# A change to a kernel

A Trainium2 kernel in Tile. Each change is traced through the code before it is run; then its result is given, and at the end why.

## The inputs

From the reference program:

~~~python
D_MODEL = 1024
BATCH = 1
SEQ = 256
DEPTH = 2
CHUNK = 64
N_A_LAYERS = max(1, DEPTH // 2)
N_B_LAYERS = DEPTH - N_A_LAYERS
GLA_HEADS = 4
GLA_DK = D_MODEL // 2 // GLA_HEADS
GLA_DV = D_MODEL // GLA_HEADS
GLA_GATE_RANK = 16
GLA_GATE_TAU = 16.0
GLA_HK = GLA_HEADS * GLA_DK
GLA_HV = GLA_HEADS * GLA_DV
GLA_IN = 2 * GLA_HK + 2 * GLA_HV + GLA_GATE_RANK
DIFF_HEADS = 8
DIFF_DH = D_MODEL // (2 * DIFF_HEADS)
DIFF_DV = 2 * DIFF_DH
DIFF_QK = DIFF_HEADS * DIFF_DH
Q_BLOCK = 128
REL_BUCKETS = 32
REL_MAX_DIST = 128
MOE_GROUPS = 4
MOE_EXPERTS_PER_GROUP = 4
MOE_EXPERTS = MOE_GROUPS * MOE_EXPERTS_PER_GROUP
MOE_TOPK = 2
MOE_FF = D_MODEL // 2
DEEPNORM_ALPHA = (2.0 * DEPTH) ** 0.25
DEEPNORM_BETA = (8.0 * DEPTH) ** -0.25
LN_EPS = 1e-5
NEG_INF = -1e30
D_CONV = 256
CONV_GROUPS = 4
CONV_WIDTH = 3
D_GMLP = 256
GMLP_HEADS = 4
GMLP_HEAD_DIM = D_GMLP // GMLP_HEADS
GMLP_CHUNK = 128
HEAD_DIM = 64
NSA_HEADS = 8
NSA_KV_HEADS = 2
NSA_GROUP = NSA_HEADS // NSA_KV_HEADS
def setup_inputs(seed=0):
    out = dict(first_inputs(seed))
    for name, value in second_inputs(seed + 1).items():
        if name != "x":
            out[name + "_2"] = value
    return out
def setup_inputs(seed=0):
    import zlib
    import numpy as np
    out = dict(_drawn_inputs(seed))
    spreads = {}
    factors = {'b_lam_k1': 8.0, 'b_lam_q2': 8.0, 'b_g_sub': 3.939, 'ck_b1_2': 2.935}
    for name, (base, spread) in spreads.items():
        noise = np.random.default_rng([zlib.crc32(name.encode()), seed]).standard_normal(out[name].shape)
        drawn = base * np.exp(spread * noise) if base else spread * noise
        out[name] = jnp.asarray(drawn.astype(out[name].dtype))
    for name, factor in factors.items():
        out[name] = (out[name] * factor).astype(out[name].dtype)
    return out
~~~

## The kernel

This version passes the check below. Parts that the changes do not touch are left out, as marked.

~~~python
import math
from contextlib import ExitStack
import concourse.bass as bass
import concourse.tile as tile
from concourse import mybir
from concourse.masks import make_identity
from concourse._compat import with_exitstack
F32 = mybir.dt.float32
F32R = mybir.dt.float32r
I32 = mybir.dt.int32
AF = mybir.ActivationFunctionType
ALU = mybir.AluOpType
AX = mybir.AxisListType.X
PSUM = bass.MemoryType.PSUM
DRAM = bass.MemoryType.DRAM
P = 128
T = 256
D = 1024
NK = D // P
# ... lines 20 to 23 left out
UNIT = 2048
HL = 4
RAW = 5
# ... lines 27 to 36 left out
def block_kernel(ctx: ExitStack, tc: tile.TileContext, A: dict, out: bass.AP, stop=None, cap=CAP):
    nc = tc.nc
    V, S, G, PE = nc.vector, nc.scalar, nc.gpsimd, nc.tensor
    def pool(stack, **kw):
        return stack.enter_context(tc.tile_pool(**kw))
    def phase_pool(stack, name, bufs=1):
        return pool(stack, name=name, bufs=bufs, reuse_waits="tile")
    const = pool(ctx, name="const", bufs=1)
    stream = pool(ctx, name="stream", bufs=1)
    base = pool(ctx, name="base", bufs=1)
    tiny = pool(ctx, name="tiny", bufs=2)
# ... lines 48 to 50 left out
    def nm(s):
        uid[0] += 1
        return f"{s}_{uid[0]}"
    def ps(tag):
        return psum.tile([P, 512], F32, tag=tag, name=nm(tag), bufs=4 if tag == "acc" else 2)
    next_unit = [0]
    behind = []
    def unit():
        u = next_unit[0]
        next_unit[0] += 1
        if u == 0:
            r = first
        else:
            r = stream.tile([P, UNIT], F32, tag="raw", name=f"raw{u}", bufs=RAW)
            nc.sync.dma_start(r, A["wts"][u])
        hi = stream.tile([P, UNIT], F32R, tag="hi", name=f"hi{u}", bufs=HL)
        lo = stream.tile([P, UNIT], F32R, tag="lo", name=f"lo{u}", bufs=HL)
        for c in range(2):
            s = slice(c * UNIT // 2, (c + 1) * UNIT // 2)
            for ins in split(hi[:, s], lo[:, s], r[:, s]):
                queue_behind(ins)
        return hi, lo
# ... lines 73 to 79 left out
        PE.matmul(o, lh, rh, start=start, stop=False)
        PE.matmul(o, lh, rl, start=False, stop=False)
        PE.matmul(o, ll, rh, start=False, stop=stop)
# ... lines 83 to 86 left out
    x32 = base.tile([P, NK, T], F32, tag="x32", name="x32_0")
    first = stream.tile([P, UNIT], F32, tag="raw", name="raw0", bufs=RAW)
# ... lines 89 to 91 left out
    ident = const.tile([P, P], F32, name="ident")
# ... lines 93 to 103 left out
    V.tensor_scalar(upper, jp, 0.0, None, op0=ALU.is_gt)
# ... lines 105 to 107 left out
    V.tensor_scalar(lower64, jp, 0.0, None, op0=ALU.is_lt)
# ... lines 109 to 114 left out
    V.tensor_scalar(mask_ge, jp, 0.0, None, op0=ALU.is_ge)
# ... lines 116 to 119 left out
    for qb in range(2):
# ... lines 121 to 123 left out
    V.tensor_scalar(cmp_neg, cmp_end, 0.0, NEG, op0=ALU.is_gt, op1=ALU.mult)
    cmp_01 = const.tile([P, 2, 15], F32, name="cmp_01")
    V.tensor_scalar(cmp_01, cmp_end, 0.0, None, op0=ALU.is_le)
# ... lines 127 to 139 left out
    def new_pair():
        return (base.tile([P, NK, T], F32R, tag="xh", name=nm("xh")),
                base.tile([P, NK, T], F32R, tag="xl", name=nm("xl")))
# ... lines 143 to 149 left out
    class LN:
        def __init__(self, gb, accs=None, scale=1.0):
# ... lines 152 to 181 left out
        def transposed(self, tb, r, put):
            for q in range(2):
                pt = ps("acc")
# ... lines 185 to 203 left out
    def mm_B(o, x, u, cb, tb=None):
# ... lines 205 to 217 left out
    def out_proj(y, us, tb, accs):
        ts_ = slice(tb * P, tb * P + P)
        for n, (wh, wl) in enumerate(us):
            for kb in range(2):
                k = n * 2 + kb
                for h in range(2):
                    s = slice(kb * 1024 + h * 512, kb * 1024 + h * 512 + 512)
                    mm3(accs[h], y[0][:, k, ts_], y[1][:, k, ts_], wh[:, s], wl[:, s], k == 0, k == NK - 1)
    def rows_to_T(r, y, tb, k0, nk, tags):
        for q in range(0, nk, 4):
            n = min(4, nk - q)
            pt = ps(tags[(q // 4) % len(tags)])
            for i in range(n):
                PE.transpose(pt[:, i * P:(i + 1) * P], r[:, (q + i) * P:(q + i + 1) * P], ident)
            sl = (slice(None), slice(k0 + q, k0 + q + n), slice(tb * P, tb * P + P))
            split(y[0][sl], y[1][sl], pt[:, :n * P].rearrange("p (a b) -> p a b", a=n))
    def gla():
        with ExitStack() as st:
# ... lines 236 to 238 left out
            for q in range(4):
                sl = (slice(None), slice(q * 2, q * 2 + 2), slice(None))
                split(x[0][sl], x[1][sl], x32[sl])
            wlr = c.tile([P, NK, 16], F32, name="wlr")
# ... lines 243 to 249 left out
            us = [unit(), unit()]
            pk = [ps("acc"), ps("acc")]
# ... lines 252 to 254 left out
            pl = ps("ma")
            for k in range(NK):
                PE.matmul(pl[:16, :T], wlr[:, k, :], x32[:, k, :], start=k == 0, stop=k == NK - 1)
            S.copy(lrT[0:16, :], pl[:16, :T])
            v = c.tile([P, 2, D], F32, name="v")
            def values(h):
                us = [unit(), unit()]
                po = [ps("ma"), ps("mb")]
# ... lines 263 to 265 left out
                for tb in range(2):
                    S.copy(v[:, tb, h * 512:(h + 1) * 512], po[tb])
            la = c.tile([P, 2, 512], F32, name="la")
            kd = c.tile([P, 2, 512], F32, name="kd")
            y = c.tile([P, 2, D], F32, name="y")
            zs = y[:, 0, :].rearrange("p (a b) -> p a b", a=2)
            t = y[:, 1, :].rearrange("p (a b) -> p a b", a=2)
            for tb in range(2):
                z = ps("acc")
# ... lines 275 to 278 left out
            S.activation(t, t, AF.Exp, scale=-1.0)
            S.activation(t, t, AF.Ln, bias=1.0)
            for tb in range(2):
                V.scalar_tensor_tensor(la[:, tb, :], zs[:, tb, :], 0.0, t[:, tb, :], op0=ALU.min, op1=ALU.subtract)
            for tb in range(2):
                after = ps("acc")
                PE.matmul(after, lower64, la[:, tb, :], start=True, stop=True)
                S.activation(kd[:, tb, :], after, AF.Exp, scale=1.0 / 16.0)
                V.tensor_tensor(kd[:, tb, :], pk[tb], kd[:, tb, :], op=ALU.mult)
            dec = c.tile([P, 4, 4], F32, name="dec")
            pd = ps("acc")
# ... lines 290 to 293 left out
            S.activation(dec.rearrange("p a b -> p (a b)"), pd[:, :16], AF.Exp, scale=1.0 / 16.0)
# ... lines 295 to 298 left out
            for i in range(2):
                u = unit()
                for cb in range(2):
                    o = ps(("ma", "mb")[cb])
                    mm_B(o, x, u, cb)
                    S.mul(qT[:, i * 2 + cb, :], o[:, :T], 128.0 ** -0.5)
# ... lines 305 to 308 left out
            gn = c.tile([P, D], F32, name="gn")
            row_bcast(S, gn, A["a_g_norm"], 0, D)
            gb = load_gb()
            bias_part(1)
            sg = c.tile([P, 2, D], F32, name="sg")
            ur = [unit() for _ in range(4)]
            prev = None
            po = {}
            def norm(tb):
                ss = tiny.tile([P, 4], F32, tag="ss", name=nm("ss"))
                rs = tiny.tile([P, 4], F32, tag="rs4", name=nm("rs4"))
                for h in range(4):
                    sl = slice((h % 2) * 256, (h % 2) * 256 + 256)
                    scr = w.tile([P, 256], F32, tag="scr", name=nm("scr"))
                    S.activation(scr, po[tb][h // 2][:, sl], AF.Square, scale=1.0 / 16.0, accum_out=ss[:, h:h + 1])
                rsqrt(rs, ss, 4)
                V.tensor_tensor(sg[:, tb, :], sg[:, tb, :], gn, op=ALU.mult)
                for h in range(4):
                    sl = slice((h % 2) * 256, (h % 2) * 256 + 256)
                    V.scalar_tensor_tensor(y[:, tb, h * 256:(h + 1) * 256], po[tb][h // 2][:, sl], rs[:, h:h + 1],
                                           sg[:, tb, h * 256:(h + 1) * 256], op0=ALU.mult, op1=ALU.mult)
            for ch in range(4):
                tb, half = divmod(ch, 2)
                pt = slice(half * 64, half * 64 + 64)
                if half == 0:
                    po[tb] = [ps("acc"), ps("acc")]
                cur = w.tile([P, 4, 256], F32, tag="state", name=nm("state"))
                for hp in range(2):
                    pkv = ps(("ma", "mb")[hp])
                    for i in range(2):
                        h = hp * 2 + i
                        PE.matmul(pkv[:, i * 256:(i + 1) * 256], kd[pt, tb, h * P:(h + 1) * P],
                                  v[pt, tb, h * 256:(h + 1) * 256], start=True, stop=True)
                    if ch == 0:
                        V.tensor_copy(cur[:, hp * 2:hp * 2 + 2, :].rearrange("p a b -> p (a b)"), pkv)
                    else:
                        for i in range(2):
                            h = hp * 2 + i
                            V.scalar_tensor_tensor(cur[:, h, :], prev[:, h, :], dec[:, h, ch:ch + 1],
                                                   pkv[:, i * 256:(i + 1) * 256], op0=ALU.mult, op1=ALU.add)
                o = ps("acc")
# ... lines 350 to 352 left out
                for h in range(4):
                    PE.matmul(po[tb][h // 2][pt, (h % 2) * 256:(h % 2) * 256 + 256],
# ... lines 355 to 358 left out
            yT = new_pair()
            us = [unit() for _ in range(4)]
            accs = []
            for tb in range(2):
                rows_to_T(y[:, tb, :], yT, tb, 0, NK, ("ma", "mb"))
                accs.append([ps("acc"), ps("acc")])
                out_proj(yT, us, tb, accs[tb])
            return LN(gb, accs), scratch, router
    def moe(layer, ln, wr, rb):
        XX = new_pair()
        xT = base.tile([P, NK, T], F32, tag="x32", name=nm("x32"))
        Xr = [[t[:, tb * 4:(tb + 1) * 4, :].rearrange("p a b -> p (a b)") for tb in range(2)] for t in XX]
        with ExitStack() as st:
# ... lines 372 to 384 left out
            def first_max(eq, val, mx):
                m = tiny.tile([P, 1], F32, tag="fm", name=nm("fm"))
                V.tensor_scalar(eq, val, mx, None, op0=ALU.is_equal)
                V.tensor_tensor(eq, eq, rev, op=ALU.mult)
                V.reduce_max(m, eq, axis=AX)
                V.tensor_scalar(eq, eq, m, None, op0=ALU.is_equal)
            routed = {}
            def route(tb):
                pl = ps("ma")
                for k in range(NK):
                    PE.matmul(pl[:, :20], xT[:, k, tb * P:(tb + 1) * P], wr[:, k, :], start=k == 0, stop=k == NK - 1)
                lg = c.tile([P, 20], F32, name=nm("lg"))
                V.tensor_tensor(lg, pl[:, :20], rb, op=ALU.add)
                gmax = c.tile([P, 1], F32, name=nm("gmax"))
                V.reduce_max(gmax, lg[:, 0:4], axis=AX)
                first_max(oh[:, tb, :], lg[:, 0:4], gmax)
                pp = ps("mb")
                for t in range(tb + 1):
                    PE.matmul(pp[:, 0:4], upper if t == tb else ones, oh[:, t, :], start=t == 0, stop=t == tb)
                V.scalar_tensor_tensor(posp[:, tb, :], pp[:, 0:4], 1.0, oh[:, tb, :], op0=ALU.add, op1=ALU.mult)
# ... lines 405 to 407 left out
            def weigh(tb):
# ... lines 409 to 414 left out
                ge, gs, es, pr, tmp = t4("ge"), t1("gs"), t4("es"), t4("pr"), c.tile([P, 4, 4], F32, name=nm("tmp"))
                V.tensor_scalar(ge, lg[:, 0:4], gmax, None, op0=ALU.subtract)
                V.tensor_tensor(tmp, lg[:, 4:20].rearrange("p (g e) -> p g e", g=4),
                                o[:, :, None].to_broadcast([P, 4, 4]), op=ALU.mult)
                V.reduce_sum(es, tmp.rearrange("p g e -> p e g"), axis=AX)
                emax, ss = t1("emax"), t1("es_s")
                V.reduce_max(emax, es, axis=AX)
                V.tensor_scalar(pr, es, emax, None, op0=ALU.subtract)
                for a, t in ((ge, gs), (pr, ss)):
                    G.tensor_tensor(a, base_e, a, op=ALU.pow)
                    V.reduce_sum(t, a, axis=AX)
                    V.reciprocal(t, t)
                V.tensor_scalar(pr, pr, ss, None, op0=ALU.mult)
                m1, m2, oh1, oh2, pr2 = t1("m1"), t1("m2"), t4("oh1"), t4("oh2"), t4("pr2")
                V.reduce_max(m1, pr, axis=AX)
                first_max(oh1, pr, m1)
                V.scalar_tensor_tensor(pr2, oh1, -2.0, pr, op0=ALU.mult, op1=ALU.add)
                V.reduce_max(m2, pr2, axis=AX)
                first_max(oh2, pr2, m2)
                V.tensor_tensor(oh1, oh1, oh2, op=ALU.add)
                V.tensor_tensor(m1, m1, m2, op=ALU.add)
                V.reciprocal(m1, m1)
                V.tensor_tensor(gs, gs, m1, op=ALU.mult)
                V.tensor_tensor(pr, pr, oh1, op=ALU.mult)
                V.tensor_scalar(pr, pr, gs, None, op0=ALU.mult)
                V.tensor_tensor(comb[:, tb], o[:, :, None].to_broadcast([P, 4, 4]),
                                pr[:, None, :].to_broadcast([P, 4, 4]), op=ALU.mult)
            def group_weights(Pg, g, tag, bank="acc"):
# ... lines 443 to 448 left out
            def group_PT(Pg, tag, bank="acc"):
                p = ps(bank)
                for tb in range(2):
                    PE.transpose(p[:, tb * P:(tb + 1) * P], Pg(tb).bitcast(F32), ident)
                PT = w.tile([P, T], F32R, tag="PT" + tag, name=nm("PT"))
                S.copy(PT, p[:, :T])
                return PT
            def gather(Pg, banks=("acc", "acc")):
                res = [w.tile([P, NK, P], F32R, tag=f"xg{i}", name=nm("xg")) for i in range(2)]
                for q in range(2):
                    for i in range(2):
# ... lines 460 to 466 left out
                        if i == 0:
                            S.copy(dst, p)
# ... lines 469 to 471 left out
            def y_parts(yacc, yh, yl):
                for h in range(2):
                    sl = slice(h * 512, (h + 1) * 512)
                    split(yh[:, sl], yl[:, sl], yacc[h])
                return yh, yl
            def y_tile():
                t = base.tile([P, 2, D], F32R, tag="x32", name=nm("yhl"))
                return t[:, 0, :], t[:, 1, :]
            def scatter(PT, yh, yl, banks=("acc", "acc")):
                res = []
                for tb in range(2):
                    res.append([ps(banks[h]) for h in range(2)])
                    for h in range(2):
                        sl = slice(h * 512, (h + 1) * 512)
# ... lines 486 to 488 left out
            def add(res):
                for tb in range(2):
                    for h in range(2):
                        sl = slice(h * 512, (h + 1) * 512)
                        V.tensor_tensor(ax[:, tb, sl], ax[:, tb, sl], res[tb][h], op=ALU.add)
            def hidden_T(h):
                p = ps("acc")
                for i in range(4):
                    PE.transpose(p[:, i * P:(i + 1) * P], h[:, i * P:(i + 1) * P], ident)
# ... lines 498 to 505 left out
            def down(e, hh, hl, PT):
                if e % 4 == 0:
                    ycur[0] = [ps("acc"), ps("acc")]
                for n in range(2):
                    dh, dl = unit()
# ... lines 511 to 513 left out
                    for fb, half in order:
                        f = n * 2 + fb
                        s = slice(fb * 1024 + half * 512, fb * 1024 + half * 512 + 512)
                        mm3(ycur[0][half], hh[:, f, :], hl[:, f, :], dh[:, s], dl[:, s],
                            e % 4 == 0 and f == 0, e % 4 == 3 and f == 3)
                if e % 4 == 3 and PT is not None:
                    add(scatter(PT, *y_parts(ycur[0], *y_tile())))
            def GU(xg, tag, us=None):
                o = ps(tag)
                for half in range(2):
                    wh, wl = us[half] if us else unit()
                    for kk in range(4):
                        k = half * 4 + kk
                        s = slice(kk * 512, kk * 512 + 512)
                        mm3(o, xg[0][:, k, :], xg[1][:, k, :], wh[:, s], wl[:, s], k == 0, k == NK - 1)
# ... lines 529 to 535 left out
            u0 = [unit(), unit()]
            for tb in range(2):
                with tc.high_priority(200):
                    r = ln.rows(tb)
                    act = ln.transposed(tb, r, lambda sl, p: S.copy(xT[sl], p))
# ... lines 541 to 550 left out
            for e in range(16):
# ... lines 552 to 554 left out
                pg_ = GU(xg, "ma", None if e else u0)
                if e == 0:
# ... lines 557 to 559 left out
                    pc = ps("acc")
                    for tb in range(2):
                        PE.matmul(pc[:, 0:4], ones, oh[:, tb, :], start=tb == 0, stop=tb == 1)
                    V.reduce_max(cnt, pc[:, 0:4], axis=AX)
# ... lines 564 to 571 left out
                pu_ = GU(xg, "mb")
# ... lines 573 to 584 left out
            with tc.If(n_max > cap):
                for g in range(4):
                    Pf = c.tile([P, 2, P], F32R, tag="Pf", name=nm("Pf"))
                    io2 = w.tile([P, P], F32, tag="h", name=nm("io2"))
                    V.tensor_scalar(io2, io, float(cap), None, op0=ALU.add)
# ... lines 590 to 592 left out
                    xg = gather(Pg, ("ma", "mb"))
                    cs = group_weights(Pg, g, "f", "ma")
                    PT = group_PT(Pg, "f", "mb")
                    x32g = c.tile([P, NK, P], F32, tag="x32g", name=nm("x32g"))
                    V.tensor_tensor(x32g, xg[0].bitcast(F32), xg[1].bitcast(F32), op=ALU.add)
                    yacc = [ps("acc"), ps("acc")]
                    for e in range(g * 4, g * 4 + 4):
                        gu = []
                        for which in range(2):
                            o = ps(("ma", "mb")[which])
                            src = (A["moe_w_gate"], A["moe_w_up"])[which]
                            for k in range(NK):
                                wt = c.tile([P, D], F32, tag="wt", name=nm("wt"))
                                nc.sync.dma_start(wt[:, :512], src[layer, e, k * P:(k + 1) * P, :])
                                PE.matmul(o, x32g[:, k, :], wt[:, :512], start=k == 0, stop=k == NK - 1)
                            gu.append(o)
# ... lines 609 to 612 left out
                        p = ps("ma")
                        for i in range(4):
                            PE.transpose(p[:, i * P:(i + 1) * P], h[:, i * P:(i + 1) * P], ident)
                        hT = w.tile([P, 4, P], F32, tag="sg", name=nm("hTf"))
                        V.tensor_copy(hT.rearrange("p a b -> p (a b)"), p)
                        for f in range(4):
                            wt = c.tile([P, D], F32, tag="wt", name=nm("wt"))
                            nc.sync.dma_start(wt, A["moe_w_down"][layer, e, f * P:(f + 1) * P, :])
                            for half in range(2):
                                PE.matmul(yacc[half], hT[:, f, :], wt[:, half * 512:(half + 1) * 512],
                                          start=e % 4 == 0 and f == 0, stop=e % 4 == 3 and f == 3)
                    t = [w.tile([P, D], F32R, tag=f"xg{i}", name=nm("yf")) for i in range(2)]
                    add(scatter(PT, *y_parts(yacc, *t), ("ma", "mb")))
            accs = scatter(pend[2], *y)
        return LN(gb, accs)
    def rel_bias():
        scratch = dram.tile([P, 8, 384], F32, name="bias_dram")
        c = base.tile([32, 2048], F32, tag="gb", name="relb")
        tab, oneh = c[:, 0:8], c[:, 512:896]
        tabb = c[:, 1024:2048].rearrange("p (h q) -> p h q", h=8)
        tc.keep_in_program_order(S.dma_start(tab, A["rel_table"]))
        S.dma_start(oneh, A["buckets"])
        V.tensor_copy(tabb, tab[:, :, None].to_broadcast([32, 8, P]))
        def part(half):
            rr = base.tile([P, 4, 384], F32, tag="x32", name=nm("rr"))
            for i in range(4):
                p = ps(("ma", "mb")[i % 2])
                PE.matmul(p[:, :384], tabb[:, half * 4 + i, :], oneh, start=True, stop=True)
                S.copy(rr[:, i, :], p[:, :384])
            S.dma_start(scratch[:, half * 4:half * 4 + 4, :], rr)
        return scratch, part
    def diff(scratch, ln):
        x, ln_step = ln_to_T(ln)
        with ExitStack() as st:
            c = phase_pool(st, "diff")
            w = phase_pool(st, "diffw", 2)
            Tb = c.tile([P, 8, 256], F32, name="Tb")
            S.dma_start(Tb, bass.AP(tensor=scratch.tensor, offset=scratch.offset + 127,
                                    ap=[[8 * 384 - 1, P], [384, 8], [1, 256]]))
            qk = [c.tile([P, 4, T], F32, name=f"qk{i}") for i in range(4)]
            wTs = c.tile([P, 8, 3, P], F32, name="wTs")
            v = c.tile([P, 2, D], F32, name="v")
            def proj_v(h, lead=None):
                us = [unit(), unit()]
                for tb in range(2):
                    if lead:
                        lead(tb)
                    o = ps("acc")
                    for half in range(2):
                        mm_A(o, x, us[half], tb, half)
                    S.copy(v[:, tb, h * 512:(h + 1) * 512], o)
            proj_v(0, ln_step)
            V.memset(Tb[0:64, :, 192:256], NEG)
            lm = c.tile([P, 4, 64], F32, name="lm")
            for i, n in enumerate(("b_lam_q1", "b_lam_k1", "b_lam_q2", "b_lam_k2")):
                row_bcast(S, lm[:, i, :], A[n], 0, 64)
            lsum = c.tile([P, 2], F32, name="lsum")
            for i in range(2):
                lsc = w.tile([P, 64], F32, tag="lsc", name=nm("lsc"))
                V.scalar_tensor_tensor(lsc, lm[:, 2 * i, :], 1.0, lm[:, 2 * i + 1, :], op0=ALU.mult, op1=ALU.mult,
                                       accum_out=lsum[:, i:i + 1])
            S.activation(lsum, lsum, AF.Exp)
            lam = c.tile([P, 1], F32, name="lam")
            V.tensor_tensor(lam, lsum[:, 0:1], lsum[:, 1:2], op=ALU.subtract)
            V.tensor_scalar(lam, lam, LAMBDA_INIT, None, op0=ALU.add)
            gsub = c.tile([P, P], F32, name="gsub")
            row_bcast(S, gsub, A["b_g_sub"], 0, P)
            V.tensor_scalar(gsub, gsub, 1.0 - LAMBDA_INIT, None, op0=ALU.mult)
            def proj_qk(i, j, cb, u):
# ... lines 682 to 730 stand in the diff
                o = ps("acc")
# ... lines 732 to 747 stand in the diff
                        PE.matmul(pos_[h // 4][:, (h % 4) * P:(h % 4 + 1) * P], wTs[:, h, qb + kb, :],
                                  v[:, kb, h * P:(h + 1) * P], start=kb == 0, stop=kb == qb)
                for hq in range(2):
                    ss = tiny.tile([P, 4], F32, tag="ss", name=nm("ss"))
                    rs = tiny.tile([P, 4], F32, tag="rs4", name=nm("rs4"))
                    for i in range(4):
                        scr = w.tile([P, P], F32, tag="scr", name=nm("scr"))
                        S.activation(scr, pos_[hq][:, i * P:(i + 1) * P], AF.Square, scale=128.0 ** -0.5,
                                     accum_out=ss[:, i:i + 1])
# ... lines 757 to 778 stand in the diff
        x, ln_step = ln_to_T(ln)
        with ExitStack() as st:
            w = phase_pool(st, "ffn", 2)
            nf = 2 * FF_PAIRS
            def h_pair(f):
                return (w.tile([P, T], F32R, tag="hh", name=nm("hh"), bufs=4),
                        w.tile([P, T], F32R, tag="hl", name=nm("hl"), bufs=4))
            def down(f, hT, dw, tb):
                fb = f % 2
                for h in range(2):
                    s = slice(fb * 1024 + h * 512, fb * 1024 + h * 512 + 512)
                    mm3(accs[tb][h], hT[0][:, tb * P:(tb + 1) * P], hT[1][:, tb * P:(tb + 1) * P],
                        dw[0][:, s], dw[1][:, s], f == 0, f == nf - 1)
            def rows_gu(ug, uu, tb):
                pg, pu = ps("ma"), ps("mb")
                mm_A(pg, x, ug, tb)
                mm_A(pu, x, uu, tb)
                sg = w.tile([P, 256], F32, tag="sg", name=nm("sg"))
                S.activation(sg, pg[:, :256], AF.Silu)
                h = w.tile([P, 256], F32, tag="h", name=nm("h"))
                V.tensor_tensor(h, pu[:, :256], sg, op=ALU.mult)
                return h
            def rows_T(h, hTs, tb, tag):
                pt = ps(tag)
                ts_ = slice(tb * P, tb * P + P)
                for fb in range(2):
                    PE.transpose(pt[:, fb * P:(fb + 1) * P], h[:, fb * P:(fb + 1) * P], ident)
                for fb in range(2):
                    split(hTs[fb][0][:, ts_], hTs[fb][1][:, ts_], pt[:, fb * P:(fb + 1) * P])
            ug, uu = unit(), unit()
            hs = []
            for tb in range(2):
                ln_step(tb)
                hs.append(rows_gu(ug, uu, tb))
            gb = load_gb()
            accs = [[ps("acc") for _ in range(2)] for _ in range(2)]
            hTs = [h_pair(0), h_pair(1)]
            dw = unit()
            for tb in range(2):
                rows_T(hs[tb], hTs, tb, ("ma", "mb")[tb])
            todo = [(fb, hTs[fb], dw) for fb in range(2)]
            for pair in range(1, FF_PAIRS - 1):
                ug, uu = unit(), unit()
                dw = None
                for fb in range(2):
                    f = pair * 2 + fb
                    pg, pu = ps("ma"), ps("mb")
                    mm_B(pg, x, ug, fb)
                    mm_B(pu, x, uu, fb)
                    sg = w.tile([P, T], F32, tag="sg", name=nm("sg"))
                    S.activation(sg, pg[:, :T], AF.Silu)
                    h = w.tile([P, T], F32, tag="h", name=nm("h"))
                    V.tensor_tensor(h, pu[:, :T], sg, op=ALU.mult)
                    hT = h_pair(f)
                    split(hT[0], hT[1], h)
                    if dw is None:
                        dw = unit()
                    todo.append((f, hT, dw))
                    while len(todo) > 1:
                        a = todo.pop(0)
                        for tb in range(2):
                            down(*a, tb)
            ug, uu = unit(), unit()
            dw = unit()
            f = nf - 2
            hTs = [h_pair(f), h_pair(f + 1)]
            for tb in range(2):
                h = rows_gu(ug, uu, tb)
                while todo:
                    a = todo.pop(0)
                    for t in range(2):
                        down(*a, t)
                rows_T(h, hTs, tb, ("ma", "mb")[tb])
                for fb in range(2):
                    down(f + fb, hTs[fb], dw, tb)
            return LN(gb, accs, 0.5)
    def mixer(l, ln):
        x, ln_step = ln_to_T(ln)
        with ExitStack() as st:
# ... lines 858 to 860 left out
            for i in range(2):
                w1.append(base.tile([P, 16, P], F32, tag=("x32", "gb")[i], name=nm("w1")))
# ... lines 863 to 866 left out
            wgl = c.tile([P, NK, 24], F32, name="wgl")
            S.dma_start(wgl, A["gate_w"][l])
            glw2 = c.tile([P, 2, NK, P], F32R, tag="early", name="glw")
# ... lines 870 to 884 left out
            uv, ug = unit(), unit()
            for tb in range(2):
                ln_step(tb)
                o = ps("ma")
                mm_A(o, x, uv, tb)
                S.copy(vv[:, tb, :], o[:, :256])
                o = ps("mb")
# ... lines 892 to 894 left out
            uc = unit()
            kxs = []
            for i in range(2):
                o = ps(("ma", "mb")[i])
                mm_B(o, x, uc, i)
                kx = w.tile([P, 16, 31], F32, tag="pr", name=nm("kx"), bufs=4)
                for par in range(2):
                    for g in range(2):
# ... lines 903 to 905 left out
                        S.copy(d[:, 8:16, :], s[:, :, 1:16])
                V.tensor_copy(kx[:, :, 30:31], pcol[:, i * 16:(i + 1) * 16][:, :, None])
                kxs.append(kx)
            uT = c.tile([P, 2, T], F32, name="uT")
            kT = c.tile([P, 2, T], F32, name="kT")
            uu = unit()
            for i in range(2):
                o = ps("acc")
                mm_B(o, x, uu, i)
                S.activation(uT[:, i, :], o[:, :T], AF.Gelu_apprx_tanh)
            uk = unit()
            for cb in range(2):
                o = ps("acc")
                mm_B(o, x, uk, cb)
                S.copy(kT[:, cb, :], o[:, :T])
            hc = []
            for i in range(2):
                p = ps(("ma", "mb")[i])
                for lp in range(16):
                    PE.matmul(p[:, :31], w1[i][:, lp, :], kxs[i][:, lp, :], start=lp == 0, stop=lp == 15)
                b1 = tiny.tile([P, 1], F32, tag="b1", name=nm("b1"))
                V.tensor_tensor(b1, p[:, 30:31], pcol[:, 32 + i:33 + i], op=ALU.add)
                hci = c.tile([P, 30], F32, name=f"hc{i}")
                S.activation(hci, p[:, :30], AF.Gelu_apprx_tanh, bias=b1)
                hc.append(hci)
            gt = c.tile([P, 2, 8, 3], F32, name="gt")
            p = ps("acc")
            for k in range(NK):
                mm3(p[:, :T], glw[0][:, k, :], glw[1][:, k, :], x[0][:, k, :], x[1][:, k, :], k == 0, k == NK - 1)
            gT = c.tile([32, T], F32, name="gT")
            S.activation(gT, p[0:32, :T], AF.Tanh, scale=0.5)
            p = ps("acc")
            for tb in range(2):
                PE.transpose(p[:, tb * 32:(tb + 1) * 32], gT[:, tb * P:(tb + 1) * P], ident[0:32, 0:32])
            V.tensor_scalar(gt.rearrange("p t h b -> p t (h b)"),
                            p[:, :64].rearrange("p (t e) -> p t e", t=2)[:, :, 0:24], 0.5, 0.5,
                            op0=ALU.mult, op1=ALU.add)
            for tb in range(2):
                bst = tiny.tile([P, 6], F32, tag="bst1", name=nm("bst1"))
                mv = tiny.tile([P, 2], F32, tag="mv", name=nm("mv"))
                rs = tiny.tile([P, 1], F32, tag="rstd", name=nm("rstd"))
# ... lines 947 to 949 left out
                V.scalar_tensor_tensor(vg[:, tb, :], vg[:, tb, :], mv[:, 0:1], gmb[:, 0, :],
                                       op0=ALU.subtract, op1=ALU.mult)
                V.scalar_tensor_tensor(vg[:, tb, :], vg[:, tb, :], rs, gmb[:, 1, :], op0=ALU.mult, op1=ALU.add)
            kcT = c.tile([P, 15], F32, name="kcT")
            p = ps("ma")
# ... lines 955 to 959 left out
            p = ps("mb")
# ... lines 961 to 967 left out
            for i in range(2):
                u = unit()
                for cb in range(2):
                    o = ps("acc")
                    mm_B(o, x, u, cb)
                    S.copy(qT[:, i * 2 + cb, :], o[:, :T])
            held = {}
            conv4 = c.tile([P, 4, 2, T], F32, tag="early", name="conv")
            conv = [conv4[:, i] for i in range(3)]
            def fill_conv(i, cb):
                if cb == 0:
                    held["u"] = unit()
                o = ps("acc")
                mm_B(o, x, held["u"], cb)
                S.copy(conv[i][:, cb, :], o[:, :T])
            yb = c.tile([P, 2, T], F32, name="yb")
            def fill_gmlp():
                for hp in range(2):
                    p = ps("acc")
# ... lines 987 to 991 left out
                    V.tensor_tensor(yb[:, hp, :].rearrange("p (c q) -> p c q", c=2),
                                    p[:, :T].rearrange("p (c q) -> p c q", c=2),
                                    bsb[:, hp, None, :].to_broadcast([P, 2, P]), op=ALU.add)
                V.tensor_tensor(yb, yb, uT, op=ALU.mult)
            fills = [fill_gmlp]
            fills += [lambda i=i, cb=cb: fill_conv(i, cb) for i in range(3) for cb in range(2)]
            cTs = []
            def cmp_scores(qb):
# ... lines 1000 to 1002 left out
                for g in range(2):
                    pc = ps("ma")
# ... lines 1005 to 1007 left out
                    V.scalar_tensor_tensor(sc[:, g * 4:g * 4 + 4, :],
                                           pc[:, :60].rearrange("p (a b) -> p a b", a=4), 0.125,
                                           cmp_neg[:, qb, None, :].to_broadcast([P, 4, 15]),
                                           op0=ALU.mult, op1=ALU.add)
                m8 = tiny.tile([P, 8], F32, tag="m8", name=nm("m8"))
                V.reduce_max(m8, sc, axis=AX)
                V.tensor_tensor(sc, sc, m8[:, :, None].to_broadcast([P, 8, 15]), op=ALU.subtract)
                S.activation(sc, sc, AF.Exp)
                s8 = tiny.tile([P, 8], F32, tag="s8", name=nm("s8"))
                V.reduce_sum(s8, sc, axis=AX)
                V.reciprocal(s8, s8)
# ... lines 1019 to 1022 left out
            def cmp_T(cp):
                pt = ps("mb")
                for g in range(2):
                    PE.transpose(pt[:, g * P:(g + 1) * P], cp[:, g * 4:g * 4 + 4, :].rearrange("p a b -> p (a b)"), ident)
                cT = w.tile([P, 2, P], F32, tag="cT", name=nm("cT"))
                S.copy(cT.rearrange("p a b -> p (a b)"), pt[:, :T])
                return cT
            steps = []
            for qb in range(2):
                per = 512 // (P * (qb + 1))
                steps += [(qb, b, g, r0) for b in range(2) for g in range(2) for r0 in range(0, 4, per)]
            prs = {}
            def scores(n):
                qb, b, g, r0 = steps[n]
                nk = P * (qb + 1)
                per = 512 // nk
                ss = tiny.tile([P, 4], F32, tag="ssn", name=nm("ssn"), bufs=4)
                mx = tiny.tile([P, 4], F32, tag="mx4", name=nm("mx4"), bufs=4)
                pr = w.tile([P, 512], F32, tag="pr", name=nm("pr"), bufs=4)
                pr3 = pr.rearrange("p (a b) -> p a b", a=per)
                p = ps("ma")
                for i in range(per):
                    PE.matmul(p[:, i * nk:(i + 1) * nk], qT[g * 64:(g + 1) * 64, r0 + i, qb * P:(qb + 1) * P],
                              kT[g * 64:(g + 1) * 64, b, :nk], start=True, stop=True)
                V.scalar_tensor_tensor(pr3, p.rearrange("p (a b) -> p a b", a=per), 0.125,
                                       mask_causal[:, None, 256 - nk:].to_broadcast([P, per, nk]),
                                       op0=ALU.mult, op1=ALU.add)
                V.reduce_max(mx[:, :per], pr3, axis=AX)
                V.tensor_scalar(mx[:, :per], mx[:, :per], -1.0, None, op0=ALU.mult)
                for i in range(per):
                    S.activation(pr3[:, i, :], pr3[:, i, :], AF.Exp, bias=mx[:, i:i + 1], accum_out=ss[:, i:i + 1])
                V.reciprocal(ss[:, :per], ss[:, :per])
                h0 = g * 4 + r0
                V.tensor_tensor(ss[:, :per], ss[:, :per], gt[:, qb, h0:h0 + per, 1 + b], op=ALU.mult)
                V.tensor_tensor(pr3, pr3, ss[:, :per, None].to_broadcast([P, per, nk]), op=ALU.mult)
                prs[n] = pr
            def weights_T(n):
                pr = prs.pop(n)
                pt = ps("mb")
                for i in range(4):
                    PE.transpose(pt[:, i * P:(i + 1) * P], pr[:, i * P:(i + 1) * P], ident)
                pT = w.tile([P, 4, P], F32, tag="pT", name=nm("pT"), bufs=4)
                S.copy(pT.rearrange("p a b -> p (a b)"), pt)
                prs["T", n] = pT
            oacc = {}
            def values(n):
                qb, b, g, r0 = steps[n]
                per = 512 // (P * (qb + 1))
                pT = prs.pop(("T", n))
                if qb not in oacc:
                    oacc[qb] = ps("acc")
# ... lines 1074 to 1076 left out
                fin = n + 1 == len(steps) or steps[n + 1][0] != qb
                for i in range(per):
                    for kb in range(qb + 1):
                        h = g * 4 + r0 + i
                        PE.matmul(oacc[qb][:, h * 64:h * 64 + 64], pT[:, i * (qb + 1) + kb, :],
                                  vv[:, kb, b * P + g * 64:b * P + g * 64 + 64],
                                  start=False, stop=fin and i == per - 1 and kb == qb, skip_group_check=True)
            orow = base.tile([P, 2, 512], F32, tag="x32", name=nm("orow"))
            gb = load_gb()
            mix = {}
            def rows_out(qb):
                S.copy(orow[:, qb, :], oacc[qb])
                rows_to_T(orow[:, qb, :], mix["yT"], qb, 4, 4, ("mb",))
            def convolve():
# ... lines 1091 to 1093 left out
                for cb in range(2):
                    cw = lambda i: pcol[:, 34 + cb * 3 + i:35 + cb * 3 + i]
                    V.tensor_scalar(ya[:, cb, :], ha[:, cb, :], cw(2), None, op0=ALU.mult)
                    V.scalar_tensor_tensor(ya[:, cb, 1:], ha[:, cb, :T - 1], cw(1), ya[:, cb, 1:],
                                           op0=ALU.mult, op1=ALU.add)
                    V.scalar_tensor_tensor(ya[:, cb, 2:], ha[:, cb, :T - 2], cw(0), ya[:, cb, 2:],
                                           op0=ALU.mult, op1=ALU.add)
                V.tensor_tensor(ya, ya, ba, op=ALU.mult)
                yT = mix["yT"] = new_pair()
                split(yT[0][:, 0:2, :], yT[1][:, 0:2, :], ya)
                split(yT[0][:, 2:4, :], yT[1][:, 2:4, :], yb)
            cps = [cmp_scores(0)]
            NS = len(steps)
            for n in range(NS + 3):
                if n < NS:
                    scores(n)
                if n == 2:
                    cps.append(cmp_scores(1))
                if fills:
                    fills.pop(0)()
                if n in (1, 4):
                    cTs.append(cmp_T(cps[len(cTs)]))
                if 2 <= n < NS + 2:
                    weights_T(n - 2)
                if n >= 3:
                    values(n - 3)
                if n == 7:
                    convolve()
                    us = [unit() for _ in range(4)]
                    rows_out(0)
                    accs = [[ps("acc"), ps("acc")]]
                    out_proj(mix["yT"], us, 0, accs[0])
            rows_out(1)
            accs.append([ps("acc"), ps("acc")])
            out_proj(mix["yT"], us, 1, accs[1])
            return LN(gb, accs)
# ... lines 1130 to 1158 left out
def _layout(inputs):
# ... lines 1160 to 1174 left out
    def moe(l):
# ... lines 1176 to 1178 left out
        for e in range(16):
            units.extend([gw[e], uw[e]])
            if e:
                units.append(dw[e - 1])
        units.append(dw[15])
# ... lines 1184 to 1187 left out
    units.append(wv[0:2])
    for j in range(2):
        for p_ in parts:
            units.append(p_[j:j + 1])
    units += [wv[2:4], rows(g["b_w_out"][0])]
    moe(1)
    def ffn(n, l):
        gw, uw = cols(g[f"ffn{n}_gate_2"][l]), cols(g[f"ffn{n}_up_2"][l])
        dw = rows(g[f"ffn{n}_down_2"][l])
        units.append(np.stack([gw, uw, dw], 1).reshape(-1, P, UNIT))
    for l in range(2):
# ... lines 1199 to 1201 left out
        for s in (np.concatenate([w[:, 2176:2304], w[:, 2432:2560]], 1), w[:, 1024:1280],
# ... lines 1203 to 1205 left out
            units.append(cols(s))
        units.append(rows(g["w_out_2"][l]))
        ffn(2, l)
    flat = np.empty((N_UNITS, P, UNIT), np.float32)
    at = 0
    for blk in units:
        flat[at:at + blk.shape[0]] = blk
        at += blk.shape[0]
# ... lines 1214 to 1269 left out
~~~

## The check

Each version is built for the chip and then run in the instruction-level simulator with its race detector on. The run must end, and the outputs must be finite and agree with the reference within bounds. A version can fail by a data race, a semaphore race, a deadlock, NaN or inf, wrong values, a read of memory that it has not written, or a refusal by the build. The simulator fills memory that was never written with NaN and refuses most reads of bytes that still belong to an earlier tile. Tile gives a tile its slot at its first write; tiles of one tag take their slots in the order in which the code first writes them, while other ready work may be reordered; a deadlock over slots is found when the kernel is built.

## Change 1, to the kernel above

~~~diff
--- before.py
+++ after.py
@@ -682,49 +682,11 @@
                 o = ps("acc")
                 mm_B(o, x, u, cb)
                 S.copy(qk[i][:, j * 2 + cb, :], o[:, :T])
-            for i in range(4):
-                u = unit()
-                for cb in range(2):
-                    proj_qk(i, 0, cb, u)
-            prs = {}
-            def scores(h, qb):
-                blk, off = divmod(h, 2)
-                hs = slice(off * 64, off * 64 + 64)
-                nk = P * (qb + 1)
-                bias = Tb[:, h, 256 - nk:256]
-                pr = w.tile([P, 2, 256], F32, tag="pr", name=nm("pr"), bufs=4)
-                sm = tiny.tile([P, 2], F32, tag="sm", name=nm("sm"), bufs=4)
-                mx = tiny.tile([P, 2], F32, tag="mx", name=nm("mx"), bufs=4)
-                p = ps("ma")
-                for i in range(2):
-                    PE.matmul(p[:, i * 256:i * 256 + nk], qk[2 * i][hs, blk, qb * P:(qb + 1) * P],
-                              qk[2 * i + 1][hs, blk, :nk], start=True, stop=True)
-                for i in range(2):
-                    V.scalar_tensor_tensor(pr[:, i, :nk], p[:, i * 256:i * 256 + nk], 0.125, bias,
-                                           op0=ALU.mult, op1=ALU.add)
-                V.reduce_max(mx, pr[:, :, :nk], axis=AX)
-                V.tensor_scalar(mx, mx, -1.0, None, op0=ALU.mult)
-                for i in range(2):
-                    S.activation(pr[:, i, :nk], pr[:, i, :nk], AF.Exp, bias=mx[:, i:i + 1],
-                                 accum_out=sm[:, i:i + 1])
-                V.reciprocal(sm, sm)
-                V.tensor_tensor(sm[:, 1:2], sm[:, 1:2], lam, op=ALU.mult)
-                V.tensor_scalar(pr[:, 1, :nk], pr[:, 1, :nk], sm[:, 1:2], None, op0=ALU.mult)
-                V.scalar_tensor_tensor(pr[:, 0, :nk], pr[:, 0, :nk], sm[:, 0:1], pr[:, 1, :nk],
-                                       op0=ALU.mult, op1=ALU.subtract)
-                prs[h, qb] = pr
-            def weights_T(h, qb):
-                pr = prs.pop((h, qb))
-                pt = ps("mb")
-                for kb in range(qb + 1):
-                    PE.transpose(pt[:, kb * P:(kb + 1) * P], pr[:, 0, kb * P:(kb + 1) * P], ident)
-                S.copy(wTs[:, h, qb:qb + qb + 1, :].rearrange("p a b -> p (a b)"), pt[:, :P * (qb + 1)])
-            steps = [(hq * 4 + i, qb) for hq in range(2) for qb in range(2) for i in range(4)]
             held = {}
-            def fill_qk(i, cb):
+            def fill_qk(i, j, cb):
                 if cb == 0:
                     held["u"] = unit()
-                proj_qk(i, 1, cb, held["u"])
+                proj_qk(i, j, cb, held["u"])
             def fill_v(tb):
                 if tb == 0:
                     held["v"] = [unit(), unit()]
@@ -732,16 +694,56 @@
                 for half in range(2):
                     mm_A(o, x, held["v"][half], tb, half)
                 S.copy(v[:, tb, 512:1024], o)
-            fill = [lambda i=i, cb=cb: fill_qk(i, cb) for i in range(4) for cb in range(2)]
-            fill += [None, lambda: fill_v(0), None, None, lambda: fill_v(1)]
+            xs = base.tile([P, 2 * D], F32, tag="x32", name=nm("xs"))
+            waiting = [xs[:, 1024:1280], xs[:, 1280:1536], xs[:, 0:512], xs[:, 512:1024]]
+            sums = [c.tile([P, 2], F32, name=f"sum{n}") for n in range(4)]
+            prs = {}
+            def scores(hq, t, i):
+                qb, first = t // 2, hq * 4 + t % 2
+                nk = P * (qb + 1)
+                hs = slice(t % 2 * 64, t % 2 * 64 + 64)
+                if i == 0:
+                    pr, sm = waiting[t].rearrange("p (a b) -> p a b", a=2), sums[t]
+                else:
+                    pr = w.tile([P, 2, 256], F32, tag="pr", name=nm("pr"), bufs=4)[:, :, :nk]
+                    sm = tiny.tile([P, 2], F32, tag="sm", name=nm("sm"), bufs=4)
+                mx = tiny.tile([P, 2], F32, tag="mx", name=nm("mx"), bufs=4)
+                p = ps("ma")
+                for o in range(2):
+                    PE.matmul(p[:, o * nk:(o + 1) * nk], qk[2 * i][hs, hq * 2 + o, qb * P:(qb + 1) * P],
+                              qk[2 * i + 1][hs, hq * 2 + o, :nk], start=True, stop=True)
+                V.scalar_tensor_tensor(pr, p[:, :2 * nk].rearrange("p (a b) -> p a b", a=2), 0.125,
+                                       Tb[:, first:first + 3:2, 256 - nk:], op0=ALU.mult, op1=ALU.add)
+                V.reduce_max(mx, pr, axis=AX)
+                V.tensor_scalar(mx, mx, -1.0, None, op0=ALU.mult)
+                for o in range(2):
+                    S.activation(pr[:, o, :], pr[:, o, :], AF.Exp, bias=mx[:, o:o + 1], accum_out=sm[:, o:o + 1])
+                V.reciprocal(sm, sm)
+                if i == 1:
+                    V.tensor_scalar(sm, sm, lam, None, op0=ALU.mult)
+                    for o in range(2):
+                        V.tensor_scalar(pr[:, o, :], pr[:, o, :], sm[:, o:o + 1], None, op0=ALU.mult)
+                        V.scalar_tensor_tensor(pr[:, o, :], waiting[t].rearrange("p (a b) -> p a b", a=2)[:, o, :],
+                                               sums[t][:, o:o + 1], pr[:, o, :], op0=ALU.mult, op1=ALU.subtract)
+                    prs[hq, t] = pr
+            def weights_T(hq, t):
+                pr = prs.pop((hq, t))
+                qb, first = t // 2, hq * 4 + t % 2
+                pt = ps("mb")
+                n = 2 * (qb + 1)
+                for i in range(n):
+                    PE.transpose(pt[:, i * P:(i + 1) * P], pr[:, i // (qb + 1), (i % (qb + 1)) * P:(i % (qb + 1) + 1) * P],
+                                 ident)
+                S.copy(wTs[:, first:first + 3:2, qb:qb + qb + 1, :],
+                       pt[:, :n * P].rearrange("p (a b c) -> p a b c", a=2, b=qb + 1))
             gb = load_gb()
             router = load_router(1)
-            y = base.tile([P, 2, D], F32, tag="x32", name=nm("y"))
             out = {}
             def rows_out(qb, banks):
                 if qb == 0:
                     out["yT"] = new_pair()
                     out["us"] = [unit() for _ in range(4)]
+                y = xs[:, (1 - qb) * D:(2 - qb) * D]
                 pos_ = [ps(t) for t in banks]
                 for h in range(8):
                     for kb in range(qb + 1):
@@ -757,22 +759,39 @@
                     rsqrt(rs, ss, 4)
                     for i in range(4):
                         h = hq * 4 + i
-                        V.scalar_tensor_tensor(y[:, qb, h * P:(h + 1) * P], pos_[hq][:, i * P:(i + 1) * P],
+                        V.scalar_tensor_tensor(y[:, h * P:(h + 1) * P], pos_[hq][:, i * P:(i + 1) * P],
                                                rs[:, i:i + 1], gsub, op0=ALU.mult, op1=ALU.mult)
-                rows_to_T(y[:, qb, :], out["yT"], qb, 0, NK, ("acc",))
+                rows_to_T(y, out["yT"], qb, 0, NK, ("acc",))
                 accs = [ps("acc"), ps("acc")]
                 out_proj(out["yT"], out["us"], qb, accs)
                 return accs
-            accs = []
-            for n in range(len(steps) + 2):
-                if n < len(steps):
-                    scores(*steps[n])
-                if n < len(fill) and fill[n]:
-                    fill[n]()
-                if n >= 2:
-                    weights_T(*steps[n - 2])
-                if n == 13:
-                    accs.append(rows_out(0, ("acc", "acc")))
+            for i in range(2):
+                for cb in range(2):
+                    fill_qk(i, 0, cb)
+            for t in range(4):
+                scores(0, t, 0)
+                fill_qk(2 + t // 2, 0, t % 2)
+            for t in range(4):
+                scores(0, t, 1)
+                fill_qk(t // 2, 1, t % 2)
+                if t >= 1:
+                    weights_T(0, t - 1)
+            for t in range(4):
+                scores(1, t, 0)
+                fill_qk(2 + t // 2, 1, t % 2)
+                if t == 0:
+                    weights_T(0, 3)
+            scores(1, 0, 1)
+            scores(1, 1, 1)
+            fill_v(0)
+            weights_T(1, 0)
+            scores(1, 2, 1)
+            fill_v(1)
+            weights_T(1, 1)
+            scores(1, 3, 1)
+            accs = [rows_out(0, ("acc", "acc"))]
+            weights_T(1, 2)
+            weights_T(1, 3)
             accs.append(rows_out(1, ("ma", "mb")))
             return LN(gb, accs), router
     def ffn(ln):
~~~

### Trace

1. The diff, hunk by hunk.
- Hunk 1: removes the up-front `proj_qk(i, 0, cb, u)` loop, the old `scores`, `weights_T` and `steps`; `fill_qk` gains `j`. Touches `qk`, tags "acc", "hi", "lo", "raw".
- Hunk 2: adds `xs` ([P, 2048], pool `base`, tag "x32"), four `waiting` views, four `sums` tiles; new `scores(hq, t, i)` and `weights_T(hq, t)`; removes the tile `y`; `y` becomes a half of `xs`. Touches "pr", "sm", "mx", "ma", "mb", `Tb`, `wTs`.
- Hunk 3: writes and transposes of `y` lose the `qb` index; a new schedule replaces the loop over `n`.

2. Order of weight units. `unit()` takes `A["wts"][u]` by a counter, so call order must match `_layout`: `wv[0:2]`, then for j in 0..1 each of `parts`, then `wv[2:4]`, then `b_w_out`. New calls: `proj_v(0)` two units; `fill_qk(0,0,0)`, `(1,0,0)`; loop 1 at t=0,2 gives i=2,3 with j=0; loop 2 at t=0,2 gives i=0,1 with j=1; loop 3 gives i=2,3 with j=1; `fill_v(0)` two; `rows_out(0)` four. This is j-major, i-minor, as the layout stacks them. At t=1,3 `cb` is 1 and `held["u"]` from t-1 is reused. The match is exact.

3. Is every `qk` block written before it is read? `proj_qk` writes `qk[i][:, j*2+cb, :]`. `scores(hq,t,i)` reads `qk[2i]`, `qk[2i+1]` at blocks hq*2 and hq*2+1.
- `scores(0,t,0)`: `qk[0]`, `qk[1]` blocks 0,1, written by the first four fills.
- `scores(0,t,1)`: `qk[2]`, `qk[3]` blocks 0,1, written in loop 1.
- `scores(1,t,0)`: blocks 2,3 of `qk[0]`, `qk[1]`, from loop 2.
- `scores(1,t,1)`: blocks 2,3 of `qk[2]`, `qk[3]`, from loop 3.
Each reader follows its writer in the trace, and Tile derives the waits from those accesses.

4. Head mapping. Old: `blk, off = divmod(h, 2)`. New: head = first + 2o = hq*4 + t%2 + 2o, so blk = hq*2 + o and off = t%2, which are the indices used. `Tb[:, first:first+3:2, ...]`: first=0 gives heads 0,2; first=1 gives 1,3; first=5 gives 5:8:2 = 5,7, inside 8. For hq=0, t=0..3 cover heads 0..3 at qb=0 and qb=1. The bias columns `256 - nk:` equal the old `256 - nk:256`.

5. Shapes. `waiting[0]`, `waiting[1]` hold 256 columns = 2×128 for qb=0; `waiting[2]`, `waiting[3]` hold 512 = 2×256 for qb=1. The four ranges 1024:1280, 1280:1536, 0:512, 512:1024 are disjoint. `p[:, o*nk:(o+1)*nk]` reaches column 512 at nk=256, one bank. `reduce_max` over [P,2,nk] gives [P,2], the shape of `mx`. The `scalar_tensor_tensor` takes one PSUM input and one SBUF input, within the limit of one PSUM tensor input stated in the Trainium skill, "PSUM — Partial Sum Buffer". `xs` is 8192 bytes a partition, the size of the removed [P,2,D] `y`; `sums` add a few padded slots.

6. Two matmuls into one bank: could they be different row tiles? The same page warns that writes from different row tiles into one bank collide. Inside one call both use `hs = slice(t % 2 * 64, ...)`, which does not depend on `o`: same row tile. Calls t and t+1 use different halves but separate "ma" tiles, and each "ma" slot is read by VectorE before reuse. Both have `start=True, stop=True` on disjoint columns; the second clears bits, not data, and nothing accumulates afterwards.

7. Arithmetic. For i=0: `waiting[t]` = exp(s1 − max), `sums[t]` = 1/sum after `V.reciprocal(sm, sm)`. For i=1: `sm` = lam/sum2, `pr` = e2·lam/sum2, then `pr = waiting*sums − pr`, with op0 mult and op1 subtract in the operand order of the old line. The result is softmax1 − lam·softmax2. `lam` is a [P,1] fp32 tile, legal as a pointer scalar. The output aliases the second input element for element, both inputs starting at partition 0.

8. Accumulator into `sums[t]` twice (hq=0, then hq=1): does the second add onto the old reciprocal? The Trainium skill, "ScalarE activation tables: per-element evaluation and per-set limits", says the sums go into the engine's accumulator, and the `accum_out` operand is the destination of that value, so the SBUF column is overwritten. The second write must follow the read in `scores(0,t,1)`; that read comes earlier in the trace, and Tile records the write-after-read edge on the same tile. The same holds for `waiting[t]`.

9. `weights_T`. qb=0: n=2, i=0,1 read `pr[:, i, 0:128]`. qb=1: n=4, (o,kb) = (0,0),(0,1),(1,0),(1,1), columns to 512. The copy views `pt` as (a=2, b=qb+1, c=128), matching `wTs[:, first:first+3:2, qb:2qb+1, :]`: slot 0 for qb=0, slots 1,2 for qb=1, three free dims. `rows_out(0)` reads slot 0 of heads 0..7, from `weights_T(0,0)`, `(0,1)`, `(1,0)`, `(1,1)`, all earlier. `rows_out(1)` reads slots 1,2 from `(0,2)`, `(0,3)`, `(1,2)`, `(1,3)`, all earlier too. `v[:, 0, 512:]` and `v[:, 1, 512:]` come from both `fill_v` calls beforehand.

10. Does `y` overwrite data still waiting? qb=0: `xs[:, 1024:2048]` covers `waiting[0]`, `waiting[1]`, last read in `scores(1,0,1)` and `scores(1,1,1)`, before `rows_out(0)`. qb=1: `xs[:, 0:1024]` covers `waiting[2]`, `waiting[3]`, last read in `scores(1,3,1)`. The pending `weights_T(1,2)`, `(1,3)` read "pr" tiles, not `xs`. All 8×128 columns of `y` are written before `rows_to_T` reads them, including 1536:2048, never touched earlier.

11. Slots.
- "pr", 4 slots: tiles (0,0)..(0,3), then (1,0)..(1,3). (1,0) needs the slot of (0,0), freed by `weights_T(0,0)`; (1,3) needs that of (0,3), freed at loop 3, t=0.
- "x32": first write of `xs` now comes in `scores(0,0,0)`. The holders just before it, `xT` and `yhl`, are used in the printed lines only inside `moe`. `ln_to_T` is left out; `x` is read through `mm_A`/`mm_B` as a hi/lo pair.
- "hi"/"lo", 4 slots: before `rows_out(0)` at most the two `fill_v` units are held across calls; the four `out["us"]` need those freed, and `fill_v(1)` precedes `rows_out(0)`.
- `new_pair()` for `yT` needs `x` released; its last reader is `fill_v(1)`.
- "acc", 4 slots: `pos_` two, `rows_to_T` two in turn, `accs[0]` two held; for qb=1 `pos_` sit on "ma"/"mb", `rows_to_T` uses the two free slots, then `accs[1]`. No cycle forms.

12. Weighing. No fault follows from the printed lines. The riskiest new access is the write of `y` into `xs` over the `waiting` views; `y = xs[:, (1 - qb) * D:(2 - qb) * D]` closes it, sending qb=0 to the half whose readers finished first, with `scores(1, 3, 1)` traced before either `rows_out`. The remaining exposure is the earlier "x32" claim and the strided four-dimensional copy at build. The version is expected to pass.

Verdict before the run: it passes the check (chance of passing: 85 in 100).

### Result

The version passed the check.

## Why change 1 passed

A near version failed with a data race:

~~~text
PsumBankConflict: PSUM bank conflict (core 0): PE WRITE(ma_838_5505) and the earlier PE WRITE(ma_838_5505) both use PSUM bank 5, partitions 0-31, and nothing orders them: the earlier instruction is PE instruction #2098 and engine PE is only synchronized with PE instructions through #2073. PSUM collision: two Tensor Engine matmuls from different row tiles (stationary operands at SBUF partitions 0 and 64, tiling mode 64x128) write the same PSUM bank quadrant (partitions 0-127 and 0-127) without ordering. The PE array runs different row tiles of one tiling mode concurrently; on trn2 this is NRT error 1004 (PSUM_COLLISION) at 4 or more fp32 columns per matmul and silently wrong sums at 1-2 colum [cut]
~~~

From that version to this one:

~~~diff
--- before.py
+++ after.py
@@ -700,6 +700,7 @@
             prs = {}
             def scores(hq, t, i):
-                qb, blk = t // 2, hq * 2 + t % 2
+                qb, first = t // 2, hq * 4 + t % 2
                 nk = P * (qb + 1)
+                hs = slice(t % 2 * 64, t % 2 * 64 + 64)
                 if i == 0:
                     pr, sm = waiting[t].rearrange("p (a b) -> p a b", a=2), sums[t]
@@ -710,9 +711,8 @@
                 p = ps("ma")
                 for o in range(2):
-                    hs = slice(o * 64, o * 64 + 64)
-                    PE.matmul(p[:, o * nk:(o + 1) * nk], qk[2 * i][hs, blk, qb * P:(qb + 1) * P],
-                              qk[2 * i + 1][hs, blk, :nk], start=True, stop=True)
+                    PE.matmul(p[:, o * nk:(o + 1) * nk], qk[2 * i][hs, hq * 2 + o, qb * P:(qb + 1) * P],
+                              qk[2 * i + 1][hs, hq * 2 + o, :nk], start=True, stop=True)
                 V.scalar_tensor_tensor(pr, p[:, :2 * nk].rearrange("p (a b) -> p a b", a=2), 0.125,
-                                       Tb[:, blk * 2:blk * 2 + 2, 256 - nk:], op0=ALU.mult, op1=ALU.add)
+                                       Tb[:, first:first + 3:2, 256 - nk:], op0=ALU.mult, op1=ALU.add)
                 V.reduce_max(mx, pr, axis=AX)
                 V.tensor_scalar(mx, mx, -1.0, None, op0=ALU.mult)
@@ -729,5 +729,5 @@
             def weights_T(hq, t):
                 pr = prs.pop((hq, t))
-                qb, blk = t // 2, hq * 2 + t % 2
+                qb, first = t // 2, hq * 4 + t % 2
                 pt = ps("mb")
                 n = 2 * (qb + 1)
@@ -735,5 +735,5 @@
                     PE.transpose(pt[:, i * P:(i + 1) * P], pr[:, i // (qb + 1), (i % (qb + 1)) * P:(i % (qb + 1) + 1) * P],
                                  ident)
-                S.copy(wTs[:, blk * 2:blk * 2 + 2, qb:qb + qb + 1, :],
+                S.copy(wTs[:, first:first + 3:2, qb:qb + qb + 1, :],
                        pt[:, :n * P].rearrange("p (a b c) -> p a b c", a=2, b=qb + 1))
             gb = load_gb()
~~~

The exposed place is the pair of 64-row matmuls that `scores` writes into one tile `p = ps("ma")`, columns `o * nk:(o + 1) * nk`, one bank.

In the near version `hs = slice(o * 64, o * 64 + 64)` stood inside the loop, so `o` = 0 took its operands from partition 0 and `o` = 1 from partition 64. That is the pair the message describes: two writes to `ma_838_5505`, bank 5, "stationary operands at SBUF partitions 0 and 64".

The rule comes from the message and from the Trainium skill, "PSUM — Partial Sum Buffer": different row tiles must not write one bank at once, and software has to order them. Program order on TensorE does not do it, since the array runs row tiles concurrently.

Here `hs = slice(t % 2 * 64, t % 2 * 64 + 64)` is fixed per call, and `o` selects the block `hq * 2 + o`. Both matmuls use one row tile; the other half comes in the next call, with its own "ma" tile. The original `scores` was protected the same way, `off` being fixed per call.

The heads of a call become `first` and `first + 2`, which `Tb[:, first:first + 3:2, 256 - nk:]` follows. A run on the chip: not run.

The trace in hindsight. The forecast was right. Step 6 decided it: `hs` "does not depend on `o`: same row tile", which is the line the near version lacked. Step 12 ranked the write of `y` over the `waiting` views as the riskiest access; the near version's run points at the shared "ma" bank. Step 2 rested on `parts` and step 11 on `ln_to_T`, both left out; step 8 inferred that `accum_out` overwrites `sums[t]`. The pass settles these, and the strided four-dimensional copy at build, for the simulator.

To carry over. When matmuls with 64-row operands are regrouped so that several write one PSUM tile, check the start partition of each one's operands. Writes from different row tiles of one tiling mode must not share a PSUM bank quadrant without ordering: give them separate PSUM tiles or an explicit ordering.
